# A change to a kernel

A Trainium2 kernel in Tile. Each change is traced through the code before it is run; then its result is given, and at the end why.

## The inputs

From the reference program:

~~~python
D_MODEL = 1024
BATCH = 1
SEQ = 1024
DEPTH = 1
CHUNK = 64
EPS = 1e-6
N_BRANCH = 2
CONV_DIM = D_MODEL
CONV_WIDTH = 3
SSM_EXPAND = 2
D_SSM = SSM_EXPAND * D_MODEL
SSM_HEAD_DIM = 64
SSM_HEADS = D_SSM // SSM_HEAD_DIM
SSM_GROUPS = 8
SSM_STATE = 128
SSM_CONV_WIDTH = 4
SSM_CONV_DIM = D_SSM + 2 * SSM_GROUPS * SSM_STATE
DT_MIN = 1e-3
DT_MAX = 1e-1
D_FF = 4 * D_MODEL
N_MOD = 6
kernel_name = "hybrid_shortconv_ssd_gated_trunk"
_drawn_inputs = setup_inputs
def setup_inputs(seed: int = 0) -> dict:
    key = jax.random.key(seed)
    ks = jax.random.split(key, 24)
    d_proj = sum(proj_sizes())
    f32 = jnp.float32
    def nrm(k, shape, scale):
        return jax.random.normal(k, shape, f32) * scale
    dt0 = jnp.exp(jax.random.uniform(ks[10], (DEPTH, SSM_HEADS), f32,
                                     np.log(DT_MIN), np.log(DT_MAX)))
    dt_bias = dt0 + jnp.log(-jnp.expm1(-dt0))
    return {
        "x": nrm(ks[0], (BATCH, SEQ, D_MODEL), 1.0),
        "c": nrm(ks[1], (BATCH, D_MODEL), 1.0),
        "w_ada": nrm(ks[2], (DEPTH, D_MODEL, N_MOD * D_MODEL), 0.5 * D_MODEL ** -0.5),
        "b_ada": nrm(ks[3], (DEPTH, N_MOD * D_MODEL), 0.02),
        "ln1": 1.0 + nrm(ks[4], (DEPTH, D_MODEL), 0.1),
        "ln2": 1.0 + nrm(ks[5], (DEPTH, D_MODEL), 0.1),
        "w_in": nrm(ks[6], (DEPTH, D_MODEL, d_proj), D_MODEL ** -0.5),
        "conv_w": nrm(ks[7], (DEPTH, CONV_WIDTH, CONV_DIM), CONV_WIDTH ** -0.5),
        "ssm_conv_w": nrm(ks[8], (DEPTH, SSM_CONV_WIDTH, SSM_CONV_DIM), SSM_CONV_WIDTH ** -0.5),
        "ssm_conv_b": nrm(ks[9], (DEPTH, SSM_CONV_DIM), 0.01),
        "dt_bias": dt_bias,
        "a_log": jnp.log(jax.random.uniform(ks[11], (DEPTH, SSM_HEADS), f32, 1.0, 16.0)),
        "d_skip": 1.0 + nrm(ks[12], (DEPTH, SSM_HEADS), 0.1),
        "ssm_norm_w": 1.0 + nrm(ks[13], (DEPTH, D_SSM), 0.1),
        "w_conv_out": nrm(ks[14], (DEPTH, CONV_DIM, D_MODEL), CONV_DIM ** -0.5),
        "w_ssm_out": nrm(ks[15], (DEPTH, D_SSM, D_MODEL), D_SSM ** -0.5),
        "w_o": nrm(ks[16], (DEPTH, D_MODEL, D_MODEL), D_MODEL ** -0.5),
        "w_up": nrm(ks[17], (DEPTH, D_MODEL, D_FF), D_MODEL ** -0.5),
        "w_down": nrm(ks[18], (DEPTH, D_FF, D_MODEL), D_FF ** -0.5),
        "final_norm": 1.0 + nrm(ks[19], (D_MODEL,), 0.1),
    }
def setup_inputs(seed=0):
    import zlib
    import numpy as np
    out = dict(_drawn_inputs(seed))
    spreads = {}
    factors = {'ssm_conv_b': 8.0, 'd_skip': 7.332, 'ssm_norm_w': 3.407}
    for name, (base, spread) in spreads.items():
        noise = np.random.default_rng([zlib.crc32(name.encode()), seed]).standard_normal(out[name].shape)
        drawn = base * np.exp(spread * noise) if base else spread * noise
        out[name] = __import__('jax').numpy.asarray(drawn.astype(out[name].dtype))
    for name, factor in factors.items():
        out[name] = (out[name] * factor).astype(out[name].dtype)
    return out
~~~

## The kernel

This version passes the check below. Parts that the changes do not touch are left out, as marked.

~~~python
import contextlib
import concourse.bass as bass
import concourse.tile as tile
from concourse import mybir
from concourse.masks import make_identity, make_upper_triangular
F32 = mybir.dt.float32
F32R = mybir.dt.float32r
I32 = mybir.dt.int32
AF = mybir.ActivationFunctionType
ALU = mybir.AluOpType
PSUM = bass.MemoryType.PSUM
DRAM = bass.MemoryType.DRAM
P = 128
T = 1024
H = 512
KT = 8
NH = 32
NG = 8
NC_ = 8
EPS = 1e-6
RSQRT_SEED = 0x5F3759DF
NYE = 4
PARTS = ((0, 512, (1, 4, 6)), (512, 256, (1, 3, 4, 6)), (768, 256, (2, 5)))
LN1, LN2, FNORM = 0, 8, 16
CONVW = 24
SCW = CONVW + 24
SCB = SCW + 128
SNW = SCB + 32
BADA = SNW + 16
DSK = BADA + 48
NPAR = DSK + 16
def hybrid_trunk(tc, xT, par, hrows, crow, wada1, wada2, win, wdt, wco, wso, wo, wup, wdt_, wdn, out):
    nc = tc.nc
    pe, act, dve, pool, sp = nc.tensor, nc.scalar, nc.vector, nc.gpsimd, nc.sync
    def tt(o, a, b, op, eng=dve):
        return eng.tensor_tensor(out=o, in0=a, in1=b, op=op)
    def stt(o, a, s, b, op0, op1):
        return dve.scalar_tensor_tensor(out=o, in0=a, scalar=s, in1=b, op0=op0, op1=op1)
    def tsc(o, a, s1, s2, op0, op1, eng=dve):
        return eng.tensor_scalar(out=o, in0=a, scalar1=s1, scalar2=s2, op0=op0, op1=op1)
    hs = [slice(0, H), slice(H, T)]
    cp = tc.alloc_tile_pool(name="const", bufs=1)
    wp = tc.alloc_tile_pool(name="weights", bufs=4)
    dp = tc.alloc_tile_pool(name="scratch", bufs=1, space=DRAM)
    cp2 = tc.alloc_tile_pool(name="const2", bufs=1, side="right")
    mm = tc.alloc_tile_pool(name="mm", bufs=4, space=PSUM)
    prm = cp.tile([P, NPAR], F32, name="prm")
    ident = cp.tile([P, P], F32, name="ident")
    tri = cp.tile([P, P], F32, name="tri")
    ones = cp.tile([P, P], F32, name="ones")
    onec = cp.tile([P, P], F32R, name="onec")
    mcol = cp.tile([P, 48], F32, name="mcol")
    s1c = cp.tile([P, 8], F32, name="s1c")
    s2c = cp.tile([P, 8], F32, name="s2c")
    g1c = cp.tile([P, 8], F32, name="g1c")
    cp.tile([P, 24], F32, name="lpad")
    dcs = cp2.tile([P, 64], F32, name="dc")
    rp = tc.alloc_tile_pool(name="rpad", bufs=1, side="right")
    rp.tile([P, 24], F32, name="rpad")
    gl_d = dp.tile([16, P, T], F32, name="gl_d")
    y_d = dp.tile([16, P, T], F32, name="y_d")
    at_d = dp.tile([8, P, T], F32, name="at_d")
    s_d = dp.tile([8, P, T], F32, name="s_d")
    ac_d = dp.tile([NH, T], F32, name="ac_d")
    ssq_d = dp.tile([NG, T], F32, name="ssq_d")
    rst_d = dp.tile([NG, T], F32, name="rst_d")
    x1_d = dp.tile([8, P, T], F32, name="x1_d")
    hid_d = dp.tile([8, P, T], F32, name="hid_d")
    op_d = dp.tile([3, 4, P, 7, H], F32, name="op_d")
    z_d = dp.tile([16, P, T], F32, name="z_d")
    yc_d = dp.tile([8, P, T], F32, name="yc_d")
    def load_raw(src):
        raw = wp.tile([P, T], F32, name="wraw", bufs=3)
        sp.dma_start(raw, src)
        return raw
    def load_w(src, raw=None, eng=dve):
        if raw is None:
            raw = load_raw(src)
        hi = wp.tile([P, T], F32R, name="whi")
        act.copy(hi, raw)
        lo = wp.tile([P, T], F32R, name="wlo")
        tt(lo, raw, hi.bitcast(F32), ALU.subtract, eng=eng)
        return hi, lo
    def split(hi, lo, src):
        act.copy(hi, src)
        tt(lo, src, hi.bitcast(F32), ALU.subtract)
    def shift_split(hi, lo, src, col):
        act.activation(hi, src, AF.Identity, bias=col)
        return stt(lo, src, col, hi.bitcast(F32), ALU.add, ALU.subtract)
    last_mm = [None]
    def mm3(outs, wh, wl, xh, xl, start, stop):
        for o, h_, l_ in zip(outs, xh, xl):
            pe.matmul(o, lhsT=wh, rhs=h_, start=start, stop=False)
            pe.matmul(o, lhsT=wh, rhs=l_, start=False, stop=False)
        for o, h_ in zip(outs, xh):
            last_mm[0] = pe.matmul(o, lhsT=wl, rhs=h_, start=False, stop=stop)
    def proj(w, xh, xl, nk=KT, base=0, halves=(0, 1), width=H):
        wh, wl = w
        ps = [mm.tile([P, H], F32, name="mm")[:, :width] for _ in halves]
        for k in range(nk):
            c0 = base + k * P
            mm3(ps, wh[:, c0:c0 + P], wl[:, c0:c0 + P], [xh[k][h] for h in halves], [xl[k][h] for h in halves],
                k == 0, k == nk - 1)
        return ps
    def gtile(g):
        return 40 + 6 * g
    def tops_of(x4, c2, dc):
        t11, t12, t21, t22 = x4
        tt(t11, t12, t11, ALU.subtract)
        stt(t12, t22, dc, t12, ALU.add, ALU.subtract)
        stt(t22, t22, c2, t11, ALU.add, ALU.subtract)
        stt(t21, t21, c2, t22, ALU.add, ALU.subtract)
        return t11, t22, t12, t21
    def strassen_pair(tp_, w0, w1, X, evac, keep=True):
        a, b, c, d = [mm.tile([P, H], F32, name="mm") for _ in range(4)]
        r0, r1 = load_raw(w0), load_raw(w1)
        k1, k2 = hs
        def prod(o, w, i, x, first, last):
            for k in range(4):
                s_ = slice(i * H + k * P, i * H + k * P + P)
                for j, (l_, r_) in enumerate(((w[0], x[k][0]), (w[0], x[k][1]), (w[1], x[k][0]))):
                    last_mm[0] = pe.matmul(o, lhsT=l_[:, s_], rhs=r_, start=first and k == j == 0,
                                           stop=k == 3 and j == 2, skip_group_check=True)
        def wsplit(src, n=T):
            hi = wp.tile([P, T], F32R, name="whi")[:, :n]
            act.copy(hi, src)
            lo = wp.tile([P, T], F32R, name="wlo")[:, :n]
            tt(lo, src, hi.bitcast(F32), ALU.subtract)
            return hi, lo
        wa = wsplit(r0)
        s12 = tp_.tile([P, T], F32, name="s12", bufs=1)
        s34 = tp_.tile([P, T], F32, name="s34", bufs=1)
        tt(s12[:, k1], r1[:, k1], r1[:, k2], ALU.add)
        tt(s12[:, k2], s12[:, k1], r0[:, k1], ALU.subtract)
        w12 = wsplit(s12)
        tt(s34[:, k1], r0[:, k1], r1[:, k1], ALU.subtract)
        tt(s34[:, k2], r0[:, k2], s12[:, k2], ALU.subtract)
        w34 = wsplit(s34)
        wb = wsplit(r1[:, k2], H)
        cu, cq = [tp_.tile([P, H], F32, name=n) for n in ("cu", "cq")]
        prod(a, wa, 0, X["11"], True, False)
        act.copy(cu, a)
        prod(b, w12, 1, X["T2"], True, True)
        tt(cu, b, cu, ALU.add)
        prod(c, w12, 0, X["T1"], True, False)
        tt(cq, c, cu, ALU.add)
        prod(d, w34, 0, X["T3"], True, False)
        tt(cq, d, cq, ALU.add)
        evac(1, 1, cq)
        prod(a, wa, 1, X["21"], False, True)
        evac(0, 0, a)
        prod(c, w34, 1, X["22"], False, True)
        cy = tp_.tile([P, H], F32, name="cy") if keep else cq
        tt(cy, c, cu, ALU.add)
        evac(0, 1, cy)
        prod(d, wb, 0, X["T4"], False, True)
        tt(cu, d, cu, ALU.add)
        evac(1, 0, cu)
    def rsqrt_eps(tp, src, scale, shape, tag):
        if shape[1] <= 8:
            n = shape[1]
            a = tp.tile([P, 32], F32, name=tag)
            m, r, t = a[:, 0:n], a[:, n:2 * n], a[:, 2 * n:3 * n]
        else:
            m, r, t = [tp.tile(shape, F32, name=tag + i) for i in "mrt"]
        tsc(m, src, scale, EPS, ALU.mult, ALU.add)
        ri = r.bitcast(I32)
        tsc(ri, m.bitcast(I32), -0.5, RSQRT_SEED, ALU.mult, ALU.add)
        for _ in range(3):
            tt(t, r, r, ALU.mult)
            stt(t, t, -0.5, m, ALU.mult, ALU.mult)
            stt(r, t, 1.5, r, ALU.add, ALU.mult)
        return r
    class Stats:
        def __init__(self, tp, pp, eng, nsum, tag=0, width=H):
            self.tp, self.pp, self.eng, self.nsum, self.tag, self.w = tp, pp, eng, nsum, tag, width
            self.n = 0
        def cols(self, sq, first, last):
            if first:
                self.st = self.pp.tile([P, H], F32, name="st")
            for j in range(self.w // P):
                pe.matmul(self.st[:, j:j + 1], lhsT=sq[:, j * P:j * P + P], rhs=ones[:, 0:1],
                          start=first and j == 0, stop=last, skip_group_check=True)
        def add(self, src):
            n, self.n = self.n, self.n + 1
            acc = self.nsum and n == 0
            s_ = self.tp.tile([P, H], F32, name="sacc" if acc else f"ssq{self.tag}", bufs=2)[:, :self.w]
            act.activation(s_, src, AF.Square)
            if acc:
                self.acc = s_
            elif n < self.nsum:
                self.last_add = tt(self.acc, self.acc, s_, ALU.add, eng=self.eng)
                if n == self.nsum - 1:
                    self.cols(self.acc, True, n == 7)
            else:
                self.cols(s_, n == 0, n == 7)
            if n == 7:
                st = self.st
                nb = self.w // P
                r = rsqrt_eps(self.tp, st[:, 0:nb], 1.0 / T, [P, nb], "nst")
                dg = self.tp.tile([P, 4, P], F32, name="sdg", bufs=1)[:, 0:nb, :]
                self.dg = tt(dg, ident.unsqueeze(1).broadcast_to([P, nb, P]), r.unsqueeze(2).broadcast_to([P, nb, P]), ALU.mult)
                self.rb = self.pp.tile([P, H], F32, name="st")[:, :self.w]
                pe.matmul(self.rb, lhsT=ones, rhs=dg.rearrange("p j t -> p (j t)"), start=True, stop=True)
    d0 = tc.alloc_tile_pool(name="dtc", bufs=1, side="right")
    dt_t = d0.tile([P, NC_, NH], F32, name="dt_t")
    de_t = d0.tile([P, NC_, NH], F32, name="de_t")
    acum = d0.tile([P, NC_, NH], F32, name="acum")
    edec = d0.tile([P, NC_, NH], F32, name="edec")
    hw = d0.tile([P, 128], F32, name="hw")
    hb = d0.tile([P, 64], F32, name="hb")[:, 0:32]
    z2 = d0.tile([P, NC_ * NH], F32, name="z2")
    up = tc.alloc_tile_pool(name="u", bufs=1, side="right")
    uh = [[up.tile([P, H], F32R, name=f"uh{k}{h}") for h in (0, 1)] for k in range(KT)]
    ul = [[up.tile([P, H], F32R, name=f"ul{k}{h}") for h in (0, 1)] for k in range(KT)]
    cbp = tc.alloc_tile_pool(name="cbp", bufs=1)
    glp = tc.alloc_tile_pool(name="glp", bufs=2)
    xk = {k: tc.alloc_tile_pool(name=f"xk{k}", bufs=1) for k in (3, 2, 1, 0)}
    p0x = tc.alloc_tile_pool(name="p0x", bufs=1)
    p0 = tc.alloc_tile_pool(name="p0", bufs=2)
    ps0 = tc.alloc_tile_pool(name="ps0", bufs=2, space=PSUM)
    cb = cbp.tile([P, T], F32, name="cb")
    ct = glp.tile([P, T], F32, name="ct", tag="glt")
    dve.memset(ones, 1.0)
    dve.tensor_copy(onec, ones)
    make_identity(nc, ident)
    make_upper_triangular(nc, tri, val=1.0, diag=True)
    crw = glp.tile([1, T], F32, name="crw", tag="glt")
    sp.dma_start(crw, crow)
    sp.dma_start(prm, par)
    for h in (0, 1):
        ps = mm.tile([P, H], F32, name="mm")
        pe.matmul(ps, lhsT=ones[0:1, :], rhs=crw[:, hs[h]], start=True, stop=True)
        act.activation(ct[:, hs[h]], ps, AF.Tanh, scale=0.5)
        stt(cb[:, hs[h]], ct[:, hs[h]], 1.0, ps, ALU.add, ALU.mult)
    xt = [[xk[k % 4].tile([P, H], F32, name=f"x{k}{h}") for h in (0, 1)] for k in range(KT)]
    wa = {}
    def load_ada(j):
        for q in (1, 0):
            wa[j, q] = p0.tile([P, T], F32, name="wada", bufs=8)
            sp.dma_start(wa[j, q], wada1[j, :, q])
    for h in (0, 1):
        for k in range(KT):
            sp.dma_start(xt[k][h], xT[k, :, hs[h]])
        if h == 0:
            load_ada(0)
    raws = [load_raw(win[f]) for f in (0, 1)]
    load_ada(1)
    raws.append(load_raw(win[2]))
    raws.append(p0.tile([P, T], F32, name='wx', bufs=1))
    sp.dma_start(raws[3], win[3])
    wps = mm.tile([P, H], F32, name="mm")
    def gemv(w_, o):
        return dve.tensor_tensor_reduce(out=w_, in0=w_, in1=cb, scale=0.5, scalar=prm[:, BADA + o:BADA + o + 1],
                                        op0=ALU.mult, op1=ALU.add, accum_out=mcol[:, o:o + 1])
    def warm(n, x_):
        for _ in range(n):
            pe.matmul(wps, lhsT=ones, rhs=x_, start=True, stop=True)
    warm(4, xt[0][0])
    st = ps0.tile([P, H], F32, name="st")
    for h in (0, 1):
        acc = None
        for k in range(KT):
            sq = p0.tile([P, H], F32, name="ssq" if k else "sacc", bufs=4 if k else 2)
            act.activation(sq, xt[k][h], AF.Square)
            if k:
                tt(acc, acc, sq, ALU.add)
            else:
                acc = sq
        for j in range(4):
            pe.matmul(st[:, 4 * h + j:4 * h + j + 1], lhsT=acc[:, j * P:j * P + P], rhs=ones[:, 0:1],
                      start=h == j == 0, stop=True, skip_group_check=True)
    warm(2, acc)
    r = rsqrt_eps(p0, st[:, 0:8], 1.0 / T, [P, 8], "nst")
    rbs = []
    for h in (0, 1):
        dg = p0.tile([P, 4, P], F32, name="sdg", bufs=1)
        rdy = tt(dg, ident.unsqueeze(1).broadcast_to([P, 4, P]),
                 r[:, 4 * h:4 * h + 4].unsqueeze(2).broadcast_to([P, 4, P]), ALU.mult)
        ps = ps0.tile([P, H], F32, name="st")
        pe.matmul(ps, lhsT=ones, rhs=dg.rearrange("p j t -> p (j t)"), start=True, stop=True)
        rb = p0x.tile([P, H], F32, name=f"rb{h}")
        rbc = act.copy(rb, ps)
        rbs.append(rb)
    ws = []
    sps = [[None, None] for _ in range(4)]
    for h in (0, 1):
        for f in range(4):
            pl, nm = (mm, "mm") if f < 2 else (ps0, ("sx", "st")[h])
            sps[f][h] = pl.tile([P, H], F32, name=nm)
    for j in range(KT):
        if j > 1:
            load_ada(j)
        if j in (0, 1):
            with tc.issue_after(rdy.ins), (tc.issue_after(rbc.ins) if j else contextlib.nullcontext()):
                for f in range(2):
                    ws.append(load_w(win[2 * j + f], raws[2 * j + f]))
        with tc.issue_after(rdy.ins) if j else contextlib.nullcontext():
            gemv(wa[j, 1], 8 + j)
            gemv(wa[j, 0], j)
        stt(s1c[:, j:j + 1], mcol[:, 8 + j:9 + j], 1.0, prm[:, LN1 + j:LN1 + j + 1], ALU.add, ALU.mult)
        for h in (0, 1):
            x_ = xt[j][h]
            stt(x_, x_, s1c[:, j:j + 1], rbs[h], ALU.mult, ALU.mult)
            rdy = shift_split(uh[j][h], ul[j][h], x_, mcol[:, j:j + 1])
        if j == 0:
            continue
        for jj in ((0, 1) if j == 1 else (j,)):
            for h in (0, 1):
                for f in range(4):
                    mm3([sps[f][h]], ws[f][0][:, jj * P:jj * P + P], ws[f][1][:, jj * P:jj * P + P],
                        [uh[jj][h]], [ul[jj][h]], jj == 0, jj == KT - 1)
    def gl_evac(f, ps):
        t = glp.tile([P, T], F32, name="glt")
        for h in (0, 1):
            act.activation(t[:, hs[h]], ps[h], AF.Tanh, scale=0.5)
        act.dma_start(gl_d[f], t)
    for f in range(4):
        gl_evac(f, sps[f])
    p0.release()
    p0x.release()
    ws = [load_w(win[f]) for f in (4, 5)]
    tks, X = [], {n: [] for n in ("11", "21", "22", "T1", "T2", "T3", "T4")}
    dc1 = dcs[:, 8:12]
    tt(dc1, mcol[:, 4:8], mcol[:, 0:4], ALU.subtract)
    for k in range(4):
        tks.append(tc.alloc_tile_pool(name=f"tk{k}", bufs=1, side="right", reuse_waits="tile"))
        with tc.issue_after(rdy.ins):
            ts4 = tops_of(xt[k] + xt[k + 4], mcol[:, 4 + k:5 + k], dc1[:, k:k + 1])
        for i, t in enumerate(ts4):
            o = [tks[-1].tile([P, H], F32R, name=f"t{i}{j}") for j in (0, 1)]
            split(*o, t)
            X[f"T{i + 1}"].append(o)
        X["11"].append([uh[k][0], ul[k][0]])
        X["21"].append([uh[k + 4][0], ul[k + 4][0]])
        X["22"].append([uh[k + 4][1], ul[k + 4][1]])
        xk[k].release()
    for f in (4, 5):
        gl_evac(f, proj(ws[f - 4], uh, ul))
    p0d = tc.alloc_tile_pool(name="p0d", bufs=1, reuse_waits="tile")
    wdr = p0d.tile([P, KT, NH], F32, name="wdr")
    sp.dma_start(wdr, wdt)
    wd = p0d.tile([P, KT, 2 * NH], F32R, name="wd")
    act.copy(wd[:, :, 0:NH], wdr)
    tt(wd[:, :, NH:2 * NH], wdr, wd[:, :, 0:NH].bitcast(F32), ALU.subtract)
    dtT = p0d.tile([2 * NH, T], F32, name="dtT", tag="dact")
    for h in (0, 1):
        ps = ps0.tile([P, H], F32, name="st")
        for k in range(KT):
            pe.matmul(ps[:2 * NH], lhsT=wd[:, k, :], rhs=uh[k][h], start=k == 0, stop=False)
            pe.matmul(ps[:2 * NH], lhsT=wd[:, k, :], rhs=ul[k][h], start=False, stop=k == KT - 1)
        act.copy(dtT[:, hs[h]], ps[:2 * NH])
    sel = p0d.tile([2 * NH, NH], F32, name="sel")
    tt(sel, ident[:2 * NH, 0:NH], ident[:2 * NH, NH:2 * NH], ALU.add)
    ps = ps0.tile([P, H], F32, name="st")
    for c in range(NC_):
        pe.matmul(ps[:, c * NH:c * NH + NH], lhsT=dtT[:, c * P:c * P + P], rhs=sel, start=True, stop=True)
    C2 = NC_ * NH
    act.copy(z2, ps[:, :C2])
    p0d.release()
    ps0.release()
    pe1 = tc.alloc_tile_pool(name="pe1", bufs=2, reuse_waits="tile")
    gem = iter(range(32))
    def gemvs(n):
        for _, i in zip(range(n), gem):
            w_ = pe1.tile([P, T + 32], F32, name="wv", bufs=1)[:, 0:T]
            pool.dma_start(w_, wada2[i])
            gemv(w_, 16 + i)
    def as3(a):
        return a.rearrange("p (c h) -> p c h", c=NC_)
    def dt_chain():
        dc_ = pe1.tile([P, T + 32], F32, name="wv", bufs=1)
        v, ev, den = [dc_[:, C2 * i:C2 * i + C2] for i in range(3)]
        dtb, alg = dc_[:, 3 * C2:3 * C2 + NH], dc_[:, 3 * C2 + NH:3 * C2 + 2 * NH]
        sp.dma_start(dtb, hrows[0].partition_broadcast(P))
        sp.dma_start(alg, hrows[1].partition_broadcast(P))
        tt(as3(v), as3(z2), dtb.unsqueeze(1).broadcast_to([P, NC_, NH]), ALU.add)
        act.activation(ev, v, AF.Abs)
        act.activation(ev, ev, AF.Exp, scale=-1.0)
        tsc(den, ev, 2.0, None, ALU.add, ALU.bypass)
        dve.reciprocal(den, den)
        tt(ev, ev, den, ALU.mult)
        tt(z2, ev, ev, ALU.mult)
        tsc(den, z2, 2.0 / 19.0, 2.0 / 17.0, ALU.mult, ALU.add)
        for n in (15, 13, 11, 9, 7, 5, 3, 1):
            tt(den, den, z2, ALU.mult)
            tsc(den, den, 2.0 / n, None, ALU.add, ALU.bypass)
        tt(den, den, ev, ALU.mult)
        dtf = dt_t.rearrange("p c h -> p (c h)")
        stt(dtf, v, 0.0, den, ALU.max, ALU.add)
        act.activation(alg, alg, AF.Exp)
        stt(as3(z2), dt_t, -1.0, alg.unsqueeze(1).broadcast_to([P, NC_, NH]), ALU.mult, ALU.mult)
        tsc(hw, prm[:, SCW:SCW + 128], 0.5, None, ALU.mult, ALU.bypass)
        tsc(hb, prm[:, SCB:SCB + 32], 0.5, None, ALU.mult, ALU.bypass)
    for f in range(6, 16, 2):
        ts_ = [glp.tile([P, T], F32, name="glt") for _ in (0, 1)]
        def gl_ev(i, h, src):
            act.activation(ts_[i][:, hs[h]], src, AF.Tanh, scale=0.5)
        if f == 8:
            dt_chain()
        elif f > 8:
            gemvs(3)
        strassen_pair(pe1, win[f], win[f + 1], X, gl_ev)
        for i in (0, 1):
            act.dma_start(gl_d[f + i], ts_[i])
    for g in range(NG):
        ts_ = [glp.tile([P, T], F32, name="glt") for _ in (0, 1)]
        def z_ev(i, h, src):
            t = ts_[i][:, hs[h]]
            act.activation(t, src, AF.Tanh, scale=0.5)
            stt(t, t, 1.0, src, ALU.add, ALU.mult)
        gemvs(3)
        strassen_pair(pe1, win[gtile(g) + 4], win[gtile(g) + 5], X, z_ev)
        for i in (0, 1):
            act.dma_start(z_d[2 * g + i], ts_[i])
    stt(s2c, mcol[:, 32:40], 1.0, prm[:, LN2:LN2 + 8], ALU.add, ALU.mult)
    tsc(g1c, mcol[:, 16:24], 0.5, None, ALU.mult, ALU.bypass)
    def taps(o, v, f):
        w0 = CONVW + 3 * f
        act.mul(o, v[:, 2:2 + T], prm[:, w0 + 2:w0 + 3])
        for j in (1, 0):
            stt(o, v[:, j:j + T], prm[:, w0 + j:w0 + j + 1], o, ALU.mult, ALU.add)
    for f0 in range(0, NYE, 2):
        ys_ = []
        for f in (f0, f0 + 1):
            y = glp.tile([P, T], F32, name="glt")
            v = pe1.tile([P, T + 32], F32, name="wv", bufs=1)
            pool.memset(v[:, 0:2], 0.0)
            keep = {}
            def v_ev(i, h, src):
                if (i, h) == (1, 1):
                    keep[0] = src
                elif (i, h) == (0, 0):
                    act.copy(y[:, hs[0]], src)
                else:
                    tt(v[:, 2 + H * h:2 + H * h + H], src, keep[0] if h else y[:, hs[0]], ALU.mult)
            strassen_pair(pe1, win[17 + 3 * f], win[16 + 3 * f], X, v_ev)
            taps(y, v, f)
            ys_.append(y)
        def y_ev(i, h, src):
            tt(ys_[i][:, hs[h]], src, ys_[i][:, hs[h]], ALU.mult)
        strassen_pair(pe1, win[18 + 3 * f0], win[21 + 3 * f0], X, y_ev)
        for i in (0, 1):
            act.dma_start(yc_d[f0 + i], ys_[i])
# ... lines 445 to 447 left out
    p0e = tc.alloc_tile_pool(name="p0e", bufs=1, reuse_waits="tile")
    ps1 = tc.alloc_tile_pool(name="ps1", bufs=2, space=PSUM)
    with tc.issue_after(last_mm[0].ins):
        strict = p0e.tile([P, P], F32, name="strict")
        tsc(strict, tri, -1.0, 1.0, ALU.mult, ALU.add)
        ps = ps1.tile([P, H], F32, name="st")
        pe.matmul(ps[:, :C2], lhsT=tri, rhs=z2, start=True, stop=True)
        act.copy(acum.rearrange("p c h -> p (c h)"), ps[:, :C2])
        ps = ps1.tile([P, H], F32, name="st")
        pe.matmul(ps[:, :C2], lhsT=strict, rhs=z2, start=True, stop=True)
        pe.matmul(ps[:, C2:2 * C2], lhsT=ones, rhs=z2, start=True, stop=True)
        v = p0e.tile([P, C2], F32, name="v")
        act.activation(v, ps[:, :C2], AF.Exp)
        act.activation(edec.rearrange("p c h -> p (c h)"), ps[:, C2:2 * C2], AF.Exp)
        tt(de_t.rearrange("p c h -> p (c h)"), dt_t.rearrange("p c h -> p (c h)"), v, ALU.mult)
        acT = p0e.tile([NH, T], F32, name="acT", tag="dact")
        for h in (0, 1):
            ps = ps1.tile([P, H], F32, name="st")
            for c in range(4):
                pe.transpose(ps[:NH, c * P:c * P + P], acum[:, 4 * h + c, :], ident)
            act.copy(acT[:, hs[h]], ps[:NH])
        act.dma_start(ac_d, acT)
    p0e.release()
    ps1.release()
    glp.release()
    cbp.release()
    p2g = [tc.alloc_tile_pool(name=f"p2g{i}", bufs=1, reuse_waits="tile") for i in (0, 1)]
    p2 = tc.alloc_tile_pool(name="p2", bufs=2, reuse_waits="tile")
    p2t = tc.alloc_tile_pool(name="p2t", bufs=2, reuse_waits="tile")
    pcf = tc.alloc_tile_pool(name="pcf", bufs=2, reuse_waits="tile")
    psA = tc.alloc_tile_pool(name="psA", bufs=2, space=PSUM)
    psB = tc.alloc_tile_pool(name="psB", bufs=1, space=PSUM)
    psC = tc.alloc_tile_pool(name="psC", bufs=1, space=PSUM)
    def xbc_tile(win_i, ci, dst):
        ps = proj(load_w(win[win_i]), uh, ul)
        raw = p2t.tile([P, T + 3], F32, name="raw")
        pool.memset(raw[:, 0:3], 0.0)
        for h in (0, 1):
            act.copy(raw[:, 3 + H * h:3 + H * h + H], ps[h])
        a = p2t.tile([P, T], F32, name="cacc")
        for h in (0, 1):
            act.activation(a[:, hs[h]], ps[h], AF.Identity, bias=hb[:, ci:ci + 1], scale=hw[:, 4 * ci + 3:4 * ci + 4])
        for j in (2, 1, 0):
            stt(a, raw[:, j:j + T], hw[:, 4 * ci + j:4 * ci + j + 1], a, ALU.mult, ALU.add)
        act.activation(dst, a, AF.Tanh)
        stt(dst, dst, 1.0, a, ALU.add, ALU.mult)
    def proj_group(g):
        pg = p2g[g % 2]
        xs = pg.tile([P, 2, T], F32, name="xs")
        bf = pg.tile([P, T], F32, name="bf")
        cf = pg.tile([P, T], F32, name="cf")
        b = gtile(g)
        xbc_tile(b + 0, 2 * g, xs[:, 0, :])
        xbc_tile(b + 1, 2 * g + 1, xs[:, 1, :])
        xbc_tile(b + 2, 16 + g, bf)
        xbc_tile(b + 3, 24 + g, cf)
        return xs, bf, cf
    def ssd_group(g, xs, bf, cf, prev):
        state = None
        for c in range(NC_):
            cs = slice(c * P, c * P + P)
            acb = p2.tile([P, 4, P], F32, name="acb")
            sp.dma_start(acb, ac_d[4 * g:4 * g + 4, cs].partition_broadcast(P))
            A = psA.tile([P, 512], F32, name="A")
            pe.matmul(A[:, 0:P], lhsT=bf[:, cs], rhs=cf[:, cs], start=True, stop=True)
            pe.transpose(A[:, 128:256], xs[:, 0, cs], ident)
            pe.transpose(A[:, 256:384], xs[:, 1, cs], ident)
            pe.transpose(A[:, 384:512], bf[:, cs], ident)
            smk = p2.tile([P, P], F32, name="smk")
            tt(smk, A[:, 0:P], tri, ALU.mult)
            xd = p2.tile([P, 4, 64], F32, name="xd")
            xq = A[:, 128:384].rearrange("p (r k) -> p r k", r=4)
            tt(xd, xq, dt_t[:, c, 4 * g:4 * g + 4].unsqueeze(2).broadcast_to([P, 4, 64]), ALU.mult)
            if c < NC_ - 1:
                bt = p2.tile([P, P], F32, name="bt")
                act.copy(bt, A[:, 384:512])
                xe = p2.tile([P, 4, 64], F32, name="xe")
                tt(xe, xq, de_t[:, c, 4 * g:4 * g + 4].unsqueeze(2).broadcast_to([P, 4, 64]), ALU.mult)
            seg = p2.tile([P, 4, P], F32, name="seg")
# ... lines 527 to 531 left out
            Bk = psB.tile([P, 512], F32, name="B")
# ... lines 533 to 537 left out
            if c > 0:
# ... lines 539 to 542 left out
                ebc = p2.tile([P, 2, P], F32, name="ebc")
                for q in (0, 1):
                    act.activation(ebc[64 * q:64 * q + 64], acb[64 * q:64 * q + 64, q::2, :], AF.Exp)
                t1 = p2.tile([P, 2, P], F32, name="t1")
# ... lines 547 to 554 left out
            if c < NC_ - 1:
                C = psC.tile([P, H], F32, name="C")[:, 0:256]
                last = pe.matmul(C, lhsT=bt, rhs=xe.rearrange("p r k -> p (r k)"), start=True, stop=True)
                ns = p2.tile([P, 4, 64], F32, name="state")
# ... lines 559 to 567 left out
            if c == 5:
                zs = [p2.tile([P, T], F32, name="zs") for _ in (0, 1)]
# ... lines 570 to 578 left out
    def finish(prev, last):
# ... lines 580 to 583 left out
        for h in (0, 1):
            sqh, sql = [p2.tile([P, H], F32R, name=n, bufs=1) for n in ("sqh", "sql")]
            split(sqh, sql, zs[0][:, hs[h]])
            row = p2.tile([1, H], F32, name="row", bufs=1)
            ps = psC.tile([P, H], F32, name="C")
# ... lines 589 to 593 left out
    def rstd(i):
        sq = p2.tile([32, P], F32, name="sq", bufs=1)
        sp.dma_start(sq, ssq_d[4 * i:4 * i + 4].rearrange("g (c t) -> (g c) t", t=P))
        r = rsqrt_eps(p2, sq, 1.0 / 1024.0, [32, P], "y")
        tsc(r, r, 0.5, None, ALU.mult, ALU.bypass)
        act.dma_start(rst_d[4 * i:4 * i + 4].rearrange("g (c t) -> (g c) t", t=P), r)
    def conv_tile(f):
        ccs = pcf.tile([P, T], F32, name="ccs")
        v = pcf.tile([P, T + 2], F32, name="vv")
# ... lines 603 to 614 left out
    def drive(gen):
        try:
            next(gen)
            return None
        except StopIteration as e:
            return e.value
# ... lines 621 to 631 left out
    yy = tc.alloc_tile_pool(name="yy", bufs=8, side="right", reuse_waits="tile")
    yc = []
    for f in range(8):
        ccs = pcf.tile([P, T], F32, name="ccs")
        sp.dma_start(ccs, yc_d[f])
        y = yy.tile([P, 2, T], F32R, name="ys")
# ... lines 638 to 642 left out
    gp = tc.alloc_tile_pool(name="gp", bufs=3, side="right", reuse_waits="tile")
    gen = ssd_group(NG - 1, *cur, prev)
    prev = None
    for f in range(8):
        drive(gen)
        gt = gp.tile([P, T], F32, name="gt")
        sp.dma_start(gt, gl_d[f])
        ps = proj(load_w(wco[f]), ych, ycl)
# ... lines 651 to 654 left out
    p4 = tc.alloc_tile_pool(name="p4", bufs=2, side="right", reuse_waits="tile")
# ... lines 656 to 658 left out
    for b in range(4):
        yh, yl = [], []
        for k in range(4):
            kk = 4 * b + k
            if k % 2 == 0:
                rb_ = p4.tile([P, T], F32, name="rb", bufs=1)
                sp.dma_start(rb_, rst_d[kk // 2].partition_broadcast(P))
            yr = p4.tile([P, T], F32, name="yr")
            sp.dma_start(yr, y_d[kk])
            stt(yr, yr, prm[:, SNW + kk:SNW + kk + 1], rb_, ALU.mult, ALU.mult)
            ys = yy.tile([P, 2, T], F32R, name="ys")
# ... lines 670 to 672 left out
        if b == 1:
            for p_ in (psC, psB, psA, p2, p2g[1], p2g[0]):
                p_.release()
            sl = tc.alloc_tile_pool(name="slots", bufs=17, reuse_waits="tile")
            p5 = tc.alloc_tile_pool(name="p5", bufs=2, side="right", reuse_waits="tile")
        for f in range(8):
            if f % 2 == 0:
                w = load_w(wso[b, f // 2])
            if b == 0:
# ... lines 682 to 685 left out
                gt = gp.tile([P, T], F32, name="gt")
# ... lines 687 to 691 left out
            if b > 1:
                gt = gp.tile([P, T], F32, name="gt")
                sp.dma_start(gt, gl_d[8 + f])
            if b == 2:
                pc = p5.tile([P, T], F32, name="pc")
                sp.dma_start(pc, at_d[f])
            ps = proj(w, yh, yl, nk=4, base=(f % 2) * 512)
            for h in (0, 1):
                if b == 1:
                    at[f][h] = sl.tile([P, H], F32, name=f"s{h}")
# ... lines 702 to 708 left out
                if b == 3:
# ... lines 710 to 712 left out
                    mh[f][h] = sl.tile([P, H], F32R, name=f"s{h}")
                    ml[f][h] = sl.tile([P, H], F32R, name=f"s{h}")
# ... lines 715 to 720 left out
    xp = tc.alloc_tile_pool(name="x1", bufs=1, side="right", reuse_waits="tile")
    p6 = tc.alloc_tile_pool(name="p6", bufs=2, side="right", reuse_waits="tile")
    tp = tc.alloc_tile_pool(name="tops", bufs=1, reuse_waits="tile")
    pst = tc.alloc_tile_pool(name="pst", bufs=2, space=PSUM)
    x1 = [[None, None] for _ in range(8)]
    u2 = [[None, None] for _ in range(8)]
    for h in (0, 1):
        st = Stats(p6, pst, pool, 7)
        for f in range(8):
            x_ = xp.tile([P, H], F32, name=f"x{f}{h}")
# ... lines 731 to 736 left out
        for k in range(8):
            x_ = x1[k][h]
            stt(x_, x_, s2c[:, k:k + 1], st.rb, ALU.mult, ALU.mult)
            u2[k][h] = [sl.tile([P, H], F32R, name=f"s{h}") for _ in (0, 1)]
            shift_split(*u2[k][h], x_, mcol[:, 24 + k:25 + k])
    u2h, u2l = [[[u2[k][h][i] for h in (0, 1)] for k in range(8)] for i in (0, 1)]
    ws = [load_w(wup[24 + i]) for i in range(4)]
    for h in (0, 1):
        for i in range(4):
            ps, = proj(ws[i], u2h, u2l, halves=(h,))
            r = p6.tile([P, H], F32, name="hid0", bufs=3)
# ... lines 748 to 750 left out
    X = {n: [] for n in ("11", "21", "22", "T1", "T2", "T3", "T4")}
    tt(dcs[:, 0:4], mcol[:, 28:32], mcol[:, 24:28], ALU.subtract)
    for k in range(4):
        for i, t in enumerate(tops_of(x1[k] + x1[k + 4], mcol[:, 28 + k:29 + k], dcs[:, k:k + 1])):
            o = [(sl.tile([P, H], F32R, name="s1") if i == 3 else tp.tile([P, H], F32R, name=f"t{i}{k}{j}")) for j in (0, 1)]
# ... lines 756 to 762 left out
    ph = tc.alloc_tile_pool(name="hids", bufs=3, side="right", reuse_waits="tile")
    pe_ = tc.alloc_tile_pool(name="up", bufs=2, side="right", reuse_waits="tile")
    def stage(src):
        hr = ph.tile([P, 2, H], F32, name="hr")
        pool.dma_start(hr, src)
        return hr
    def stage_hid(i):
        return stage(hid_d[i].rearrange("p (h t) -> p h t", h=2))
    ups = [(8 * s + k, 8 * s + k + 4, s, k) for s in range(3) for k in range(4)] + [(28, 29, 3, 4), (30, 31, 3, 6)]
    for i0, i1, s, k in ups:
        hp = pe_.tile([P, 7, H], F32, name="hp")
        def up_evac(i, h, src):
            r = hp[:, 2 * i + h, :]
            act.activation(r, src, AF.Relu)
            act.activation(r, r, AF.Square)
# ... lines 778 to 794 left out
    op = tc.alloc_tile_pool(name="ops", bufs=5, reuse_waits="tile")
    xp = tc.alloc_tile_pool(name="x2", bufs=1, reuse_waits="tile")
    ds = tc.alloc_tile_pool(name="ds", bufs=4, side="right", reuse_waits="tile")
    x1 = [[xp.tile([P, H], F32, name=f"y{f}{h}") for h in (0, 1)] for f in range(8)]
    cus = [xp.tile([P, H], F32, name=f"c{p}") for p in range(4)]
    def operand(srcs):
        t = op.tile([P, 2, 4, H], F32R, name="op")
        for q, s_ in enumerate(srcs):
            split(t[:, 0, 2 * q:2 * q + 2, :], t[:, 1, 2 * q:2 * q + 2, :], s_())
        return t
    def hid_block(b):
        hh, hl = [], []
        for j in (0, 1):
            t = operand([lambda i=4 * b + 2 * j + q: hrs.pop(0) if hrs else stage_hid(i) for q in (0, 1)])
            for q in (0, 1):
                hh.append([t[:, 0, 2 * q + h, :] for h in (0, 1)])
                hl.append([t[:, 1, 2 * q + h, :] for h in (0, 1)])
        return hh, hl
    def gate(f, h, src):
        stt(x1[f][h], src, mcol[:, 40 + f:41 + f], x1[f][h], ALU.mult, ALU.add)
# ... lines 815 to 820 left out
        ps = proj(w, hh, hl, nk=4, base=(f % 2) * 512)
        for h in (0, 1):
            gate(f, h, ps[h])
    def raw_of(s, parts):
        r = ds.tile([P, 2, H], F32, name="dr")
        for i, (f, k) in enumerate(parts):
            sp.dma_start(r[:, i, :], wdt_[s, f, :, hs[k]])
        return [r[:, i, :] for i in range(len(parts))]
    for s in range(3):
        bank, s12 = [None] * 4, [None] * 4
        def piece(n, p):
# ... lines 832 to 836 left out
            if n == 2:
                a21, a22 = raw_of(s, [(f1, 0), (f1, 1)])
                a11, = raw_of(s, [(f0, 0)])
                s12[p] = ds.tile([P, 2, H], F32, name="s12")
# ... lines 841 to 845 left out
            v = ds.tile([P, H], F32, name="s34", bufs=3)
# ... lines 847 to 853 left out
        for n, blk in enumerate((0, 2, 5, 4, 3, 1, 6)):
            t = operand([lambda q=q: stage(op_d[s, 2 * q:2 * q + 2, :, blk, :].rearrange("k p t -> p k t")) for q in (0, 1)])
            first = n in (0, 2, 3, 5)
            for q in (0, 1):
                wh = wp.tile([P, T], F32R, name="whi")
                wl = wp.tile([P, T], F32R, name="wlo")
# ... lines 860 to 867 left out
                for i in (0, 1):
                    p = 2 * q + i
                    if first:
                        bank[p] = mm.tile([P, H], F32, name="mm")
# ... lines 872 to 887 left out
    p7 = tc.alloc_tile_pool(name="p7", bufs=2, side="right", reuse_waits="tile")
    hh, hl = hid_block(1)
    ws = [load_w(wdn[1, i]) for i in range(4)]
    for t0, tw, onpool in PARTS:
        h, o = t0 // H, t0 % H
        win_ = slice(o, o + tw)
        st = Stats(p7, pst, pool, 6, width=tw)
# ... lines 895 to 902 left out
        rbs_ = p7.tile([P, H], F32, name="ut")[:, :tw]
# ... lines 904 to 912 left out
def kernel(**inputs):
# ... lines 914 to 917 left out
    D = 1024
    def cols(v):
        v = np.asarray(v)
        return v.reshape(-1, P).T
    def tiles(w, kt=KT):
        k, f = w.shape
        return np.ascontiguousarray(w.reshape(k // P, P, f // P, P).transpose(2, 1, 0, 3)).reshape(f // P, P, k)
    def kblocks(w):
        k, f = w.shape
        r = w.reshape(k // 512, 4, P, f // 256, 2, P)
        return np.ascontiguousarray(r.transpose(0, 3, 2, 4, 1, 5)).reshape(k // 512, f // 256, P, 1024)
    x = a["x"][0]
    wada = a["w_ada"][0]
# ... lines 931 to 956 left out
        "win": tiles(np.concatenate(order, axis=1)),
# ... lines 958 to 967 left out
    aps = [nc.dram_tensor(k, v.shape, mybir.dt.from_np(v.dtype), kind="ExternalInput").ap() for k, v in arrays.items()]
    out = nc.dram_tensor("out_T", (8, P, T), F32, kind="ExternalOutput").ap()
# ... lines 970 to 975 left out
~~~

## The check

Each version is built for the chip and then run in the instruction-level simulator with its race detector on. The run must end, and the outputs must be finite and agree with the reference within bounds. A version can fail by a data race, a semaphore race, a deadlock, NaN or inf, wrong values, a read of memory that it has not written, or a refusal by the build. The simulator fills memory that was never written with NaN and refuses most reads of bytes that still belong to an earlier tile. Tile gives a tile its slot at its first write; tiles of one tag take their slots in the order in which the code first writes them, while other ready work may be reordered; a deadlock over slots is found when the kernel is built.

## Change 1, to the kernel above

~~~diff
--- before.py
+++ after.py
@@ -226,100 +226,200 @@
     make_identity(nc, ident)
     make_upper_triangular(nc, tri, val=1.0, diag=True)
     crw = glp.tile([1, T], F32, name="crw", tag="glt")
+    block = nc.cur_bb.bb.instructions
+    head = len(block)
     sp.dma_start(crw, crow)
     sp.dma_start(prm, par)
     for h in (0, 1):
         ps = mm.tile([P, H], F32, name="mm")
         pe.matmul(ps, lhsT=ones[0:1, :], rhs=crw[:, hs[h]], start=True, stop=True)
-        act.activation(ct[:, hs[h]], ps, AF.Tanh, scale=0.5)
-        stt(cb[:, hs[h]], ct[:, hs[h]], 1.0, ps, ALU.add, ALU.mult)
+        rows_c = (ps,) if h == 0 else (rows_c[0], ps)
+    wps = mm.tile([P, H], F32, name="mm")
+    def warm(n):
+        for _ in range(n):
+            pe.matmul(wps[:, 0:P], lhsT=ones, rhs=ones, start=True, stop=True)
     xt = [[xk[k % 4].tile([P, H], F32, name=f"x{k}{h}") for h in (0, 1)] for k in range(KT)]
     wa = {}
+    def load_x(h):
+        for k in range(KT):
+            sp.dma_start(xt[k][h], xT[k, :, hs[h]])
     def load_ada(j):
         for q in (1, 0):
-            wa[j, q] = p0.tile([P, T], F32, name="wada", bufs=8)
+            wa[j, q] = p0.tile([P, T], F32, name="wada", bufs=4)
             sp.dma_start(wa[j, q], wada1[j, :, q])
-    for h in (0, 1):
-        for k in range(KT):
-            sp.dma_start(xt[k][h], xT[k, :, hs[h]])
-        if h == 0:
-            load_ada(0)
-    raws = [load_raw(win[f]) for f in (0, 1)]
-    load_ada(1)
-    raws.append(load_raw(win[2]))
-    raws.append(p0.tile([P, T], F32, name='wx', bufs=1))
-    sp.dma_start(raws[3], win[3])
-    wps = mm.tile([P, H], F32, name="mm")
+    whs, wls, raws = [], [], []
+    def load_f(f):
+        raws.append(load_raw(win[f]))
+        pl, nh, nl, n = (wp, "whi", "wlo", None) if f < 4 else (p0, "whx", "wlx", 4)
+        whs.append(pl.tile([P, T], F32R, name=nh, bufs=n))
+        wls.append(pl.tile([P, T], F32R, name=nl, bufs=n))
+    def halves_of(f):
+        act.copy(whs[f], raws[f])
+        act.mul(wls[f], raws[f], -1.0)
+        pool.dma_start(wls[f], win[f], accum_op=ALU.add)
     def gemv(w_, o):
         return dve.tensor_tensor_reduce(out=w_, in0=w_, in1=cb, scale=0.5, scalar=prm[:, BADA + o:BADA + o + 1],
                                         op0=ALU.mult, op1=ALU.add, accum_out=mcol[:, o:o + 1])
-    def warm(n, x_):
-        for _ in range(n):
-            pe.matmul(wps, lhsT=ones, rhs=x_, start=True, stop=True)
-    warm(4, xt[0][0])
+    load_x(0)
+    load_ada(0)
+    for f in range(3):
+        load_f(f)
+    load_ada(1)
+    for f in range(3, 6):
+        load_f(f)
+    load_ada(2)
+    accs = {}
+    def square(h, k):
+        sq = p0.tile([P, H], F32, name="ssq" if k else "sacc", bufs=2 if k else 1)
+        act.activation(sq, xt[k][h], AF.Square)
+        if k:
+            tt(accs[h], accs[h], sq, ALU.add)
+        else:
+            accs[h] = sq
     st = ps0.tile([P, H], F32, name="st")
-    for h in (0, 1):
-        acc = None
-        for k in range(KT):
-            sq = p0.tile([P, H], F32, name="ssq" if k else "sacc", bufs=4 if k else 2)
-            act.activation(sq, xt[k][h], AF.Square)
-            if k:
-                tt(acc, acc, sq, ALU.add)
-            else:
-                acc = sq
+    def sums(h):
         for j in range(4):
-            pe.matmul(st[:, 4 * h + j:4 * h + j + 1], lhsT=acc[:, j * P:j * P + P], rhs=ones[:, 0:1],
+            pe.matmul(st[:, 4 * h + j:4 * h + j + 1], lhsT=accs[h][:, j * P:j * P + P], rhs=ones[:, 0:1],
                       start=h == j == 0, stop=True, skip_group_check=True)
-    warm(2, acc)
-    r = rsqrt_eps(p0, st[:, 0:8], 1.0 / T, [P, 8], "nst")
-    rbs = []
-    for h in (0, 1):
-        dg = p0.tile([P, 4, P], F32, name="sdg", bufs=1)
-        rdy = tt(dg, ident.unsqueeze(1).broadcast_to([P, 4, P]),
-                 r[:, 4 * h:4 * h + 4].unsqueeze(2).broadcast_to([P, 4, P]), ALU.mult)
+    def root(h):
+        r = rsqrt_eps(p0, st[:, 4 * h:4 * h + 4], 1.0 / T, [P, 4], "nst")
+        dg = p0.tile([P, 4, P], F32, name="sdg", tag="ssq", bufs=2)
+        tt(dg, ident.unsqueeze(1).broadcast_to([P, 4, P]), r.unsqueeze(2).broadcast_to([P, 4, P]), ALU.mult)
+        return dg
+    def spread(dg):
         ps = ps0.tile([P, H], F32, name="st")
         pe.matmul(ps, lhsT=ones, rhs=dg.rearrange("p j t -> p (j t)"), start=True, stop=True)
-        rb = p0x.tile([P, H], F32, name=f"rb{h}")
-        rbc = act.copy(rb, ps)
+        return ps
+    def keep_rb(ps):
+        rb = p0x.tile([P, H], F32, name=f"rb{len(rbs)}")
+        act.copy(rb, ps)
         rbs.append(rb)
-    ws = []
-    sps = [[None, None] for _ in range(4)]
+    def scale_col(j):
+        gemv(wa[j, 1], 8 + j)
+        stt(s1c[:, j:j + 1], mcol[:, 8 + j:9 + j], 1.0, prm[:, LN1 + j:LN1 + j + 1], ALU.add, ALU.mult)
+    def scaled(j, h, rb=None):
+        x_ = xt[j][h]
+        stt(x_, x_, s1c[:, j:j + 1], rbs[h] if rb is None else rb, ALU.mult, ALU.mult)
+    def shift_hi(j, h):
+        act.activation(uh[j][h], xt[j][h], AF.Identity, bias=mcol[:, j:j + 1])
+    def shift_lo(j, h):
+        return stt(ul[j][h], xt[j][h], mcol[:, j:j + 1], uh[j][h].bitcast(F32), ALU.add, ALU.subtract)
+    sps = {}
+    def part(js, fs, h, kinds=(0, 1, 2)):
+        for f in fs:
+            if (f, h) not in sps:
+                pl, nm = (mm, "mm") if (f < 4) == (h == 0) else (ps0, "sx" if f % 4 < 2 else "st")
+                sps[f, h] = pl.tile([P, H], F32, name=nm)
+        for j in js:
+            for f in fs:
+                for i in kinds:
+                    w_, v_ = ((whs, uh), (whs, ul), (wls, uh))[i]
+                    pe.matmul(sps[f, h], lhsT=w_[f][:, j * P:j * P + P], rhs=v_[j][h], start=j == i == 0,
+                              stop=j == KT - 1 and i == 2, skip_group_check=True)
+    def gl_half(f, h):
+        t = glp.tile([P, T], F32, name="glt")
+        for i in (0, 1):
+            act.activation(t[:, hs[i]], sps[f + i, h], AF.Tanh, scale=0.5)
+            act.dma_start(gl_d[f + i][:, hs[h]], t[:, hs[i]])
+    rbs = []
+    warm(16)
+    for k in range(KT):
+        square(0, k)
     for h in (0, 1):
-        for f in range(4):
-            pl, nm = (mm, "mm") if f < 2 else (ps0, ("sx", "st")[h])
-            sps[f][h] = pl.tile([P, H], F32, name=nm)
+        act.activation(ct[:, hs[h]], rows_c[h], AF.Tanh, scale=0.5)
+        stt(cb[:, hs[h]], ct[:, hs[h]], 1.0, rows_c[h], ALU.add, ALU.mult)
+    sums(0)
+    warm(8)
+    halves_of(0)
+    dg = root(0)
+    ps = spread(dg)
+    halves_of(1)
+    warm(10)
+    scale_col(0)
+    scaled(0, 0, ps)
+    keep_rb(ps)
+    gemv(wa[0, 0], 0)
+    shift_hi(0, 0)
+    for f in range(4):
+        part((0,), (f,), 0, (0,))
+    for f in range(4):
+        part((0,), (f,), 0, (1,))
+    halves_of(2)
+    halves_of(3)
+    for j in range(1, KT):
+        scale_col(j)
+        shift_lo(j - 1, 0)
+        scaled(j, 0)
+        gemv(wa[j, 0], j)
+        shift_hi(j, 0)
+        if j == 1:
+            load_ada(3)
+            load_x(1)
+            halves_of(4)
+        if j == 2:
+            load_ada(4)
+            load_f(6)
+            load_f(7)
+            part((1,), range(4), 0, (0, 1))
+            part((0, 1), range(4), 0, (2,))
+            halves_of(5)
+        if j == 3:
+            load_ada(5)
+            part((2,), range(4), 0)
+            part((0, 1, 2), (4, 5), 0, (0, 1))
+            square(1, 0)
+            square(1, 1)
+            halves_of(6)
+        if j == 4:
+            load_ada(6)
+            part((3,), range(4), 0)
+            part((3,), (4, 5), 0, (0, 1))
+            part((0, 1, 2, 3), (4, 5), 0, (2,))
+            for k in (2, 3, 4):
+                square(1, k)
+            halves_of(7)
+            part((0, 1, 2, 3), (6,), 0, (0, 1))
+        if j == 5:
+            load_ada(7)
+            part((4,), range(6), 0)
+            part((4,), (6,), 0, (0, 1))
+            for k in (5, 6, 7):
+                square(1, k)
+            part((0, 1, 2, 3, 4), (6,), 0, (2,))
+            sums(1)
+        if j == 6:
+            part((5,), range(7), 0)
+            dg = root(1)
+        if j == 7:
+            keep_rb(spread(dg))
+            part((6,), range(7), 0)
+            part(range(7), (7,), 0)
+    shift_lo(7, 0)
+    part((7,), range(8), 0)
+    scaled(0, 1)
     for j in range(KT):
-        if j > 1:
-            load_ada(j)
-        if j in (0, 1):
-            with tc.issue_after(rdy.ins), (tc.issue_after(rbc.ins) if j else contextlib.nullcontext()):
-                for f in range(2):
-                    ws.append(load_w(win[2 * j + f], raws[2 * j + f]))
-        with tc.issue_after(rdy.ins) if j else contextlib.nullcontext():
-            gemv(wa[j, 1], 8 + j)
-            gemv(wa[j, 0], j)
-        stt(s1c[:, j:j + 1], mcol[:, 8 + j:9 + j], 1.0, prm[:, LN1 + j:LN1 + j + 1], ALU.add, ALU.mult)
-        for h in (0, 1):
-            x_ = xt[j][h]
-            stt(x_, x_, s1c[:, j:j + 1], rbs[h], ALU.mult, ALU.mult)
-            rdy = shift_split(uh[j][h], ul[j][h], x_, mcol[:, j:j + 1])
-        if j == 0:
-            continue
-        for jj in ((0, 1) if j == 1 else (j,)):
-            for h in (0, 1):
-                for f in range(4):
-                    mm3([sps[f][h]], ws[f][0][:, jj * P:jj * P + P], ws[f][1][:, jj * P:jj * P + P],
-                        [uh[jj][h]], [ul[jj][h]], jj == 0, jj == KT - 1)
-    def gl_evac(f, ps):
-        t = glp.tile([P, T], F32, name="glt")
-        for h in (0, 1):
-            act.activation(t[:, hs[h]], ps[h], AF.Tanh, scale=0.5)
-        act.dma_start(gl_d[f], t)
-    for f in range(4):
-        gl_evac(f, sps[f])
+        shift_hi(j, 1)
+        if j < KT - 1:
+            scaled(j + 1, 1)
+        rdy = shift_lo(j, 1)
+        if j < 4:
+            gl_half(2 * j, 0)
+        part((j,), range(4, 8), 1)
+    for f in (0, 2):
+        for f_ in (f, f + 1):
+            part(range(KT), (f_,), 1)
+    last_of = {}
+    pinned = {e_.engine for e_ in (pe, act, dve, sp)}
+    for i_ in block[head:]:
+        if i_.engine in pinned:
+            if i_.engine in last_of:
+                tc.add_manual_dep(i_, last_of[i_.engine].name, mybir.DependencyInfo(
+                    mybir.DependencyClass.NoSync, mybir.DependencyReason.DATA))
+            last_of[i_.engine] = i_
+    for f in (4, 6, 0, 2):
+        gl_half(f, 1)
     p0.release()
     p0x.release()
-    ws = [load_w(win[f]) for f in (4, 5)]
     tks, X = [], {n: [] for n in ("11", "21", "22", "T1", "T2", "T3", "T4")}
     dc1 = dcs[:, 8:12]
     tt(dc1, mcol[:, 4:8], mcol[:, 0:4], ALU.subtract)
@@ -335,8 +435,6 @@
         X["21"].append([uh[k + 4][0], ul[k + 4][0]])
         X["22"].append([uh[k + 4][1], ul[k + 4][1]])
         xk[k].release()
-    for f in (4, 5):
-        gl_evac(f, proj(ws[f - 4], uh, ul))
     p0d = tc.alloc_tile_pool(name="p0d", bufs=1, reuse_waits="tile")
     wdr = p0d.tile([P, KT, NH], F32, name="wdr")
     sp.dma_start(wdr, wdt)
@@ -392,14 +490,14 @@
         stt(as3(z2), dt_t, -1.0, alg.unsqueeze(1).broadcast_to([P, NC_, NH]), ALU.mult, ALU.mult)
         tsc(hw, prm[:, SCW:SCW + 128], 0.5, None, ALU.mult, ALU.bypass)
         tsc(hb, prm[:, SCB:SCB + 32], 0.5, None, ALU.mult, ALU.bypass)
-    for f in range(6, 16, 2):
+    for f in range(8, 16, 2):
         ts_ = [glp.tile([P, T], F32, name="glt") for _ in (0, 1)]
         def gl_ev(i, h, src):
             act.activation(ts_[i][:, hs[h]], src, AF.Tanh, scale=0.5)
-        if f == 8:
+        if f == 10:
             dt_chain()
-        elif f > 8:
-            gemvs(3)
+        elif f > 10:
+            gemvs(4)
         strassen_pair(pe1, win[f], win[f + 1], X, gl_ev)
         for i in (0, 1):
             act.dma_start(gl_d[f + i], ts_[i])
~~~

### Trace

1. The diff, in its order.
- Setup hunk: `block`/`head` mark the instruction list. Both row matmuls now keep their banks in `rows_c`. `wps` moves up and `warm` uses `ones`.
- Loads: `wada` bufs go 8 to 4 and `wx` goes. `load_f` makes raw, `whs[f]` and `wls[f]` tiles (`whi`/`wlo` for f<4, `whx`/`wlx` with 4 bufs in `p0` otherwise). `halves_of` fills them by `act.copy`, `act.mul` and an accumulating `pool.dma_start`.
- Statistics: `sacc` 1, `ssq` 2, `sdg` shares tag `ssq`; `square`, `sums`, `root`, `spread` and `keep_rb` per half.
- Projection: `part` issues matmuls for chosen k-tiles, f, half and kinds; `sps[f, h]` comes from `mm` or `ps0`. `gl_half` stores pairs.
- Pinning: NoSync edges per engine for PE, ACT, DVE and SP.
- Later hunks: the projection of f 4, 5 goes, the gl loop starts at 8, `dt_chain` at 10, `gemvs(4)` after.

2. SBUF space in bytes while `p0` lives. Left: const 3584, weights 11·4096 = 45056, `cb` 4096, `glp` 8192, `xk` 32768, `p0x` 4096. `p0`: wada 16384, whx 16384, wlx 16384, sacc 2048, ssq 4096, nst 256, so 55552. Left is 153344. Right: 256 + 96 + 5888 + 65536 = 71776. Total 225120, against 229376 active. The Trainium skill also gives about 208 KiB after the descriptor scratch. The unchanged gate stage already needs 60928 + 24704 + 71776 + 65536 = 222944, which exceeds that figure, so the build does not apply the whole reserve here. 4256 bytes remain under the active size; no refusal follows from the printed numbers.

3. PSUM slots in `mm` (4). First writes: `rows_c[0]`, `rows_c[1]`, `wps`, `sps[0,0]`. Then `sps[1,0]` and `sps[2,0]` need the row banks, last read by the two `stt` into `cb`, which are traced earlier. `sps[3,0]` needs `wps`, last written by `warm(10)`, earlier too. In the last loop, trip j=0 asks for four `mm` tiles (4..7, half 1). `gl_half(0, 0)` frees two; the other two are freed by `gl_half(2, 0)` at j=1, which is traced after the PE request. Is that a cycle? ACT reaches `gl_half(2, 0)` through `shift_hi(1, 1)`, which needs `scaled(1, 1)` on DVE, and neither needs the half-1 matmuls. PE merely waits.

4. `ps0`. Tag `st`: the statistics tile, `spread` of half 0, `sps[6,0]` (freed by `keep_rb`), `spread` of half 1 at j=7 (takes the statistics slot after `root(1)` at j=6), then `sps[7,0]` after `keep_rb`. Tag `sx`: 4 and 5. The half-1 tiles of f 0..3 follow `gl_half(4, 0)` and `gl_half(6, 0)` at j=2 and 3. Closed. `sums(1)` has no start flag; its columns 4..7 have their bits cleared by the first matmul of `sums(0)`, so they overwrite.

5. `wraw` has 3 slots. SP waits at `raws[3]` for `halves_of(0)`, at 4 for `halves_of(1)`, at 5 for `halves_of(2)`. `load_ada(2)` follows and needs `wa[0,1]` and `wa[0,0]`, consumed by `scale_col(0)` and `gemv(wa[0, 0], 0)`. `halves_of(2)` itself needs only raw 2, loaded before. No SP cycle shows.

6. Legality of `pool.dma_start(wls[f], win[f], accum_op=ALU.add)`: source F32, destination F32R. The Trainium skill ties accumulate and cast during DMA to the GpSimd queue, and this is that queue. `act.mul` by -1 writes the negative rounded value, and adding the source leaves the low half. Its dependency on `wls[f]` is traced, so it waits.

7. Now each new read against its writer in trace order. After `shift_hi(0, 0)`:
`for f in range(4): part((0,), (f,), 0, (0,))`
`for f in range(4): part((0,), (f,), 0, (1,))`
`halves_of(2)`
`halves_of(3)`
Kind 0 is `(whs, uh)`, kind 1 is `(whs, ul)`. Run by hand:
- f=0: lhsT `whs[0]`, written by `halves_of(0)` before `root(0)`. rhs `uh[0][0]`, written by `shift_hi(0, 0)`. Good.
- f=1: `whs[1]`, written by `halves_of(1)` after `spread`. Good.
- f=2: `whs[2][:, 0:128]`. `load_f(2)` loaded `raws[2]` and only called `pl.tile(...)` for `whs[2]`. Who writes it before this matmul? The only writer is `act.copy(whs[f], raws[f])` in `halves_of(2)`, which stands after both loops.
- f=3: `whs[3]`, likewise, in `halves_of(3)`.

8. Could the scheduler put the writer first? Dependencies are taken from the access history as traced: a read followed by a write of the same tile is a WAR, so `halves_of(2)` is held behind the matmul. The pins keep PE in trace order as well. No edge brings the ACT copy forward, and reordering may not reverse a tracked pair.

9. The second loop, kind 1, reads `ul[0][0]` for all four f. Its sole writer is `shift_lo(j - 1, 0)` at j=1, the first trip of the loop below. `ul[0][0]` sits in the `u` pool with bufs=1, whose bytes no earlier tile in the printed code has held. So four more matmuls read bytes with no writer, f=0 and f=1 included.

10. Does a later matmul redo these products? At j=2, `part((1,), range(4), 0, (0, 1))` takes only k-tile 1, and `part((0, 1), range(4), 0, (2,))` takes only kind 2. Kinds 0 and 1 of k-tile 0 occur nowhere else for f 0..3, half 0. The bad products would stay in `sps[0..3, 0]` and go to `gl_d`.

11. Remaining reads of the same sort. f 4 and 5 are first used at j=3, after `halves_of(4)` at j=1 and `halves_of(5)` at j=2. f 6 is used at j=4 after `halves_of(6)` at j=3; f 7 at j=7 after j=4. `part((1,), ...)` at j=2 follows `shift_lo(1, 0)` in that trip. These close. Gemv count: 4+4+24 = 32, all `wada2` tiles covered.

12. Weighing. The slot and space questions close. The fault met first is the f=2 matmul reading `whs[2]` before any write, then `whs[3]`, then `ul[0][0]`; it holds on every schedule. The simulator's fill there is NaN. The forecast is a read of unwritten memory.

Verdict before the run: it reads memory that it has not written, or goes out of bounds (chance of passing: 4 in 100).

### Result

The version read memory that it had not written, or went out of bounds.

~~~text
RuntimeError: Attempt to read data for sbuf tensor whi_226 (id: 83) accessed memory that's uninitialized
~~~

## Trying a fix

Steps 7 and 9 hold. The tensor `whi_226` fits `whs[2]`, the first tile of step 7 with no writer; 226 and id 83 are only labels. A repair must trace `halves_of(2)` and `halves_of(3)` before the kind 0 matmuls, and `shift_lo(0, 0)` before the kind 1 ones.

~~~diff
--- before.py
+++ after.py
@@ -341,10 +341,8 @@
     gemv(wa[0, 0], 0)
     shift_hi(0, 0)
+    halves_of(2)
+    halves_of(3)
     for f in range(4):
         part((0,), (f,), 0, (0,))
-    for f in range(4):
-        part((0,), (f,), 0, (1,))
-    halves_of(2)
-    halves_of(3)
     for j in range(1, KT):
         scale_col(j)
@@ -357,4 +355,5 @@
             load_x(1)
             halves_of(4)
+            part((0,), range(4), 0, (1,))
         if j == 2:
             load_ada(4)
~~~

Each k-tile 0 product of f 0 to 3 now follows its writers, and none is lost or doubled. The TensorE, ScalarE, VectorE and SP streams keep their own order, since only matmuls move past other engines' work, and no tile is added. `halves_of(3)` needs `raws[3]`, whose slot `halves_of(0)` frees earlier, so no cycle appears. The remaining risk is a fault hidden so far, such as the rounding of the accumulating DMA into F32R or a race there. Chance of passing: 86 in 100.

The patched version passed the check.

The pass confirms that the patch cures the fault; the patched version was not run on a chip. TensorE keeps its issue order and no product is lost, so nothing of the change is given up. No run tested either hunk alone, so the `ul[0][0]` half rests on the code. Every other `part` call follows its writers, and no further place needs mending.

## Why change 1 failed

The deciding rule is Tile's, not a line of the kernel: it keeps the traced order of a read and a later write of one tile, so a copy traced after a matmul cannot supply it. Before the change, `load_w` allocated and filled each pair in one call, and `shift_split` wrote both halves before `mm3`.

A chip would be harmed too, by the code: the matmuls would multiply leftover SBUF bytes, and nothing recomputes those products before they pass through tanh to `gl_d`; not run.

The trace in hindsight. The forecast was right and by the real cause. Step 7 decided it; step 9's second fault is absent from the patched version too, though no message ever showed it.

Step 5 is false in one phrase: "`halves_of(2)` itself needs only raw 2". The ACT pin also puts its copy behind `shift_hi(0, 0)`, which needs `gemv(wa[0, 0], 0)`, and step 8 adds the earlier matmul read. Its finding of no SP cycle stands.

Recounted: 153344 + 71776 = 225120 bytes, 4256 under 229376, and 4 + 4 + 24 gemvs = 32. Step 8 rested on how the builder tracks a read before a write; the message agrees with it. The patched version's pass settles the space, slot and accumulating-DMA doubts for the check only.

To carry over. When a change moves the reads of a tile, or the calls that fill it, find for each read, index by index, the writer of every operand earlier in the traced code.
